# A change to a kernel

A Trainium2 kernel in raw Bass. Each change is traced through the code before it is run; then its result is given, and at the end why.

## The inputs

From the reference program:

~~~python
D_MODEL = 1024
BATCH = 1
SEQ = 256
DEPTH = 1
D_MIX = D_MODEL
D_POOL = D_MIX // 2
POOL_WINDOWS = (2, 4, 8, 16)
N_POOL_GROUPS = len(POOL_WINDOWS)
POOL_GROUP = D_POOL // N_POOL_GROUPS
D_ATTN = D_MIX - D_POOL
HEAD_DIM = 64
N_HEADS = D_ATTN // HEAD_DIM
DILATED_PATTERNS = ((128, 1), (512, 4), (2048, 16))
Q_BLOCK = 128
N_EXPERTS = 32
TOP_K = 4
D_EXPERT = D_MODEL
SWIGLU_LIMIT = 7.0
SWIGLU_ALPHA = 1.702
EPS = 1e-5
NEG_INF = -1e30
kernel_name = 'hybrid_pool_dilated_attn_moe'
_drawn_inputs = setup_inputs
def setup_inputs(seed: int = 0) -> dict:
    key = jax.random.key(seed)
    ks = jax.random.split(key, 14)
    f32 = jnp.float32
    d_in = D_POOL + 3 * D_ATTN
    nrm = lambda k, shape, scale: jax.random.normal(k, shape, f32) * scale
    return {
        'x': nrm(ks[0], (BATCH, SEQ, D_MODEL), 1.0),
        'g_mix': 1.0 + nrm(ks[1], (DEPTH, D_MODEL), 0.02),
        'w_in': nrm(ks[2], (DEPTH, D_MODEL, d_in), D_MODEL ** -0.5),
        'w_pool': nrm(ks[3], (DEPTH, N_POOL_GROUPS, POOL_GROUP, POOL_GROUP), POOL_GROUP ** -0.5),
        'pool_scale': 1.0 + nrm(ks[4], (DEPTH, D_POOL), 0.02),
        'w_out': nrm(ks[5], (DEPTH, D_MIX, D_MODEL), D_MIX ** -0.5),
        'g_ffn': 1.0 + nrm(ks[6], (DEPTH, D_MODEL), 0.02),
        'w_router': nrm(ks[7], (DEPTH, D_MODEL, N_EXPERTS), D_MODEL ** -0.5),
        'b_router': nrm(ks[8], (DEPTH, N_EXPERTS), 0.01),
        'w_gu': nrm(ks[9], (DEPTH, N_EXPERTS, D_MODEL, 2 * D_EXPERT), D_MODEL ** -0.5),
        'b_gu': nrm(ks[10], (DEPTH, N_EXPERTS, 2 * D_EXPERT), 0.01),
        'w_down': nrm(ks[11], (DEPTH, N_EXPERTS, D_EXPERT, D_MODEL), D_EXPERT ** -0.5),
        'b_down': nrm(ks[12], (DEPTH, N_EXPERTS, D_MODEL), 0.01),
        'g_final': 1.0 + nrm(ks[13], (D_MODEL,), 0.02),
    }
def setup_inputs(seed=0):
    import zlib
    import numpy as np
    out = dict(_drawn_inputs(seed))
    spreads = {}
    factors = {'b_gu': 8.0, 'b_down': 8.0, 'g_final': 2.745}
    for name, (base, spread) in spreads.items():
        noise = np.random.default_rng([zlib.crc32(name.encode()), seed]).standard_normal(out[name].shape)
        drawn = base * np.exp(spread * noise) if base else spread * noise
        out[name] = __import__('jax').numpy.asarray(drawn.astype(out[name].dtype))
    for name, factor in factors.items():
        out[name] = (out[name] * factor).astype(out[name].dtype)
    return out
~~~

## The kernel

This version passes the check below. Parts that the changes do not touch are left out, as marked.

~~~python
from contextlib import ExitStack
import concourse.bass as bass
import numpy as np
from concourse import mybir
F32 = mybir.dt.float32
F32R = mybir.dt.float32r
I32 = mybir.dt.int32
U32 = mybir.dt.uint32
ALU = mybir.AluOpType
ACT = mybir.ActivationFunctionType
AX = mybir.AxisListType
P = 128
T, D = 256, 1024
TT = T // P
DC = D // P
DP = 512
DA = 512
H, HD = 8, 64
WINDOWS = (2, 4, 8, 16)
PATTERNS = ((128, 1), (512, 4), (2048, 16))
E, K, FE = 32, 4, 1024
LIMIT, ALPHA, EPS = 7.0, 1.702, 1e-5
NEG = -1e30
SLOTS = 64
# ... lines 25 to 41 stand in the diff
def constants():
    c = np.zeros((P, N_CONST), np.float32)
    def put(name, a):
        lo, hi = _AT[name]
        c[:a.shape[0], lo:hi] = a
    r = np.arange(P)
    put("ident", np.eye(P))
    put("earlier", r[:, None] < r[None, :])
# ... lines 50 to 55 stand in the diff
    lncount = np.where(seen > 0, np.log(np.maximum(seen, 1)), NEG)
    put("lncount0", lncount[:P, :P])
    put("lncount1", lncount[P:])
    put("invcount", np.tile(np.concatenate([1.0 / np.minimum(np.arange(PAD) + 1.0, w) for w in WINDOWS]), (P, 1)))
    return c
def hybrid_layer(nc, x, g_mix, w_in, w_pool, pool_scale, w_out, g_ffn, w_router, b_router,
                 w_gu, b_gu, w_down, b_down, g_final, consts, out):
    KB = 1024
    with ExitStack() as ctx:
        def sem(name):
            return ctx.enter_context(nc.semaphore(name))
# ... lines 67 to 69 left out
        def at(name, shape, dt, off):
            size = 4
            for s in shape[1:]:
                size *= s
            assert off + size <= arena_bytes, (name, off, size)
            return nc.alloc_sbuf_tensor_at(name, shape, dt, offset=base + off)
# ... lines 76 to 83 stand in the diff
        actT = at("actT", [P, 2, DC, SLOTS], F32, 150 * KB)
        biased = at("biased", [P, DC, 2, SLOTS], F32, 154 * KB)
# ... lines 86 to 89 left out
        biasT = at("biasT", [P, 2 * DC, E], F32, 180 * KB)
        comb2 = at("comb2", [P, TT, P], F32, 182 * KB)
# ... lines 92 to 120 stand in the diff
        vau = at("vau", [P, TT, H, HD + 1], F32, 197 * KB)
        prT = at("prT", [P, 3 * H, P], F32, 168 * KB)
        bgu = at("bgu", [E, 2 * FE], F32, 150 * KB)
        junk2 = [at(f"junk2{t}", [P, D], F32, (192 * KB + 256, 188 * KB)[t]) for t in range(TT)]
        h2T = at("h2T", [P, DC, T], F32, 128 * KB)
# ... lines 126 to 128 left out
        def small(name, shape, dt=F32):
# ... lines 130 to 162 left out
        most = small("most", [P, 1])
        over = small("over", [P, 4])
        nover = small("nover", [P, 1])
        further = small("further", [P, 1], I32)
        cpair = small("cpair", [P, TT, 2])
        rpair = small("rpair", [P, TT, 2])
        assert top[0] <= 197 * KB + 4 * TT * H * (HD + 1)
# ... lines 170 to 173 left out
        def c_(name, rows=P):
            lo, hi = _AT[name]
            return cst[0:rows, lo:hi]
        def bc(ap, *dims):
# ... lines 178 to 184 stand in the diff
            sem("ident_loaded"), sem("const_loaded"), sem("vec_loaded"),
            [sem(f"wout_loaded{b}") for b in range(DC // 2)])
        wpool_loaded, router_loaded = sem("wpool_loaded"), sem("router_loaded")
        wout_high, wout_low, half_projected = sem("wout_high"), sem("wout_low"), sem("half_projected")
        bgu_loaded, bdown_loaded = sem("bgu_loaded"), sem("bdown_loaded")
        gT_loaded, gfin_loaded = sem("gT_loaded"), sem("gfin_loaded")
# ... lines 191 to 196 left out
        win_high, win_low, ymix_dve = (
            [sem(f"win_high{h}") for h in range(2)], [sem(f"win_low{h}") for h in range(2)], sem("ymix_dve"))
# ... lines 199 to 217 left out
        unit_used = sem("unit_used")
        biasT_ready, bias_added = sem("biasT_ready"), sem("bias_added")
        gu_copied, outputs_ready = sem("gu_copied"), sem("outputs_ready")
# ... lines 221 to 223 left out
            sem("first_disp"), sem("disp_ready"), sem("gated_ready"), sem("gathered"), sem("xT_ready"))
        pair_copied, disp_turned, dispT_ready = sem("pair_copied"), sem("disp_turned"), sem("dispT_ready")
# ... lines 226 to 233 stand in the diff
            sp.dma_start(cst[:, 0:P], consts[:, 0:P]).then_inc(ident_loaded, 16)
            for t in range(TT):
# ... lines 236 to 242 stand in the diff
            sp.dma_start(wrt[:], w_router[0].rearrange("(c p) e -> p c e", p=P)).then_inc(router_loaded, 16)
            sp.dma_start(brt[:], b_router.broadcast_to([P, E])).then_inc(router_loaded, 16)
            sp.dma_start(gT[:].rearrange("p (k r) -> p k r", r=4),
                         g_ffn.rearrange("a (k p r) -> p (a k) r", p=P, r=4)).then_inc(gT_loaded, 16)
            for b in range(DC // 2):
# ... lines 248 to 262 stand in the diff
            sp.wait_ge(win_used, 1)
# ... lines 264 to 316 stand in the diff
            sp.wait_ge(stored, 16 * TT)
        @block.gpsimd
        def _(pool):
            steps = [0]
            def link(ins):
                steps[0] += 1
                ins.then_inc(pool_step, 1)
                pool.wait_ge(pool_step, steps[0])
            pool.memset(vau[:, :, :, HD:HD + 1], 1.0).then_inc(pads_ready, 1)
            pool.wait_ge(rsb_turned, 1)
            pool.memset(uT[:, :, 0:PAD], 0.0).then_inc(pads_ready, 1)
# ... lines 328 to 333 left out
            pool.tensor_tensor(wsB[:, 3:4, 15:W], wsA[:, 3:4, 15:W], wsA[:, 3:4, 7:W - 8], ALU.add).then_inc(windows_summed, 1)
            pool.wait_ge(windows_summed, 1)
            for g, w in enumerate(WINDOWS):
                ins = pool.tensor_tensor(pooled[:, g, 0:PAD], (wsA, wsB)[g % 2][:, g, PAD:2 * PAD],
                                         c_("invcount")[:, g * PAD:(g + 1) * PAD], ALU.mult)
            link(ins)
            pool.wait_ge(means_ready, 1)
            pool.tensor_tensor(pooled[:], pooled[:], uT[:, :, PAD:W], ALU.subtract).then_inc(pooled_ready, 1)
            pool.wait_ge(projected, 3)
            pool.memset(comb2[:], 0.0).then_inc(comb2_zeroed, 1)
            pool.wait_ge(comb2_zeroed, 1)
# ... lines 345 to 351 stand in the diff
        @block.scalar
        def _(act):
            act.dma_start(vecs[0:DC, :], g_mix.rearrange("a (c p) -> (a c) p", p=P)).then_inc(vec_loaded, 16)
            act.dma_start(vecs[DC:DC + 4, :], pool_scale.rearrange("a (c p) -> (a c) p", p=P)).then_inc(vec_loaded, 16)
            act.dma_start(vecs[DC + 4:2 * DC + 4, :], g_ffn.rearrange("a (c p) -> (a c) p", p=P)).then_inc(vec_loaded, 16)
            act.wait_ge(ident_loaded, 16)
# ... lines 358 to 364 stand in the diff
                    ins = act.activation(hTh[:, c, :], ps[:, b, (c % 2) * T:(c % 2 + 1) * T], ACT.Copy,
# ... lines 366 to 388 left out
            act.activation(qT[:].rearrange("p c t -> p (c t)"), ps[:, 6:8, :].rearrange("p a b -> p (a b)"),
                           ACT.Copy).then_inc(q_ready, 1)
            def wout_part(c):
                if c % 2 == 0:
                    act.wait_ge(wout_loaded[c // 2], 16)
                act.activation(wouth[:, c, :], wout[:, c, :], ACT.Copy).then_inc(wout_high, 1)
# ... lines 395 to 411 left out
            for n in (0, 2, 4):
                act.wait_ge(probs_turned, n + 1)
                act.activation(prT[:, 4 * n:4 * n + 4, :].rearrange("p a b -> p (a b)"), ps[:, 4 + n % 4, :],
                               ACT.Copy).then_inc(prT_act, 1)
# ... lines 416 to 423 left out
            for b in range(2):
                act.activation(mixh[1][:, 2 * b:2 * b + 2, :].rearrange("p a b -> p (a b)"), ps[:, 6 + b, :],
                               ACT.Copy).then_inc(ymix_ready, 1)
# ... lines 427 to 434 left out
            def copy_turned(count, t, c, n, bank):
                act.wait_ge(h2_turned, count)
                act.activation(h2T[:, c:c + n, t * P:(t + 1) * P], ps[:, bank, 0:n * P].rearrange("p (c t) -> p c t", c=n),
                               ACT.Copy).then_inc(h2T_act, 1)
# ... lines 439 to 447 left out
            act.activation(junk2[1][:, 512:D], acc[:, 1, 512:D], ACT.Square, accum_out=ssqh[:, 1:2]).then_inc(squares, 1)
# ... lines 449 to 456 left out
            def gu_copy(e, half, used):
                act.wait_ge(unit_used, used)
                if not (isinstance(e, int) and e == 0):
                    act.wait_ge(gu_turned, e)
                act.activation(gu[:].rearrange("p (r q) -> p r q", r=8),
                               ps[:, GU[half]:GU[half] + 2, :].rearrange("p a b -> p (a b)").rearrange(
                                   "p (q r) -> p r q", r=8), ACT.Copy).then_inc(gu_copied, 1)
# ... lines 464 to 466 left out
            def y_copy(i, half, used):
                act.wait_ge(unit_used, used)
                if not isinstance(i, int):
                    act.wait_ge(scattered, i * 4)
# ... lines 471 to 477 stand in the diff
            def iteration(i, last):
                gu_copy(i * 2 + 1, 1, used(i, GU_U))
                sigmoid(i * 2 + 1)
                y_copy(i, 0, used(i, 6))
                if not last:
                    gu_copy(i * 2 + 2, 0, used(i, 10))
                    sigmoid(i * 2 + 2)
                    y_copy(i, 1, used(i, 12))
                else:
                    act.activation(scrap[:, 5:6], c_("ones")[:, 0:1], ACT.Sqrt)
                    act.wait_ge(unit_used, used(i, ITER_U - GU_U))
                    act.activation(ysc[0:SLOTS, 1, :], ps[0:SLOTS, Y[1], :], ACT.Copy).then_inc(outputs_ready, 1)
# ... lines 490 to 493 left out
            for t in range(TT):
                act.wait_ge(added, last_pair * 4 + 2 + TT + 2 * t)
# ... lines 496 to 501 left out
            act.activation(outs[:, 0, :], outs[:, 0, :], ACT.Copy, scale=rs[:, 0:1]).then_inc(out_ready[0], 1)
        @block.vector
        def _(dve):
            steps = [0]
            def link(ins):
                steps[0] += 1
                ins.then_inc(dve_step, 1)
                dve.wait_ge(dve_step, steps[0])
            dve.wait_ge(vec_turned, 1)
            dve.tensor_copy(vecT[:], ps[:, 7, 0:2 * DC + 4]).then_inc(vec_ready, 1)
# ... lines 512 to 518 stand in the diff
                for c in (2 * b, 2 * b + 1):
                    ins = dve.scalar_tensor_tensor(
                        out=hTl[:, c, :], in0=ps[:, b, (c % 2) * T:(c % 2 + 1) * T], scalar=vecT[:, c:c + 1],
                        in1=hTh[:, c, :].bitcast(F32), op0=ALU.mult, op1=ALU.subtract)
# ... lines 523 to 541 left out
            for c in range(DC):
                win_rest(1, c)
                if c == 4:
                    dve.wait_ge(rsb_turned, 1)
                    dve.tensor_copy(rsb[:], ps[:, 2, 0:T]).then_inc(rsb_ready, 1)
# ... lines 547 to 551 left out
            by_rstd(uT[:, :, PAD:W], 4).then_inc(u_ready, 1)
# ... lines 553 to 562 left out
            def mask_and_max(n, sm, bank, lncount, keys):
                dve.wait_ge(scores, n + 1)
                dve.scalar_tensor_tensor(
                    out=sm[:], in0=ps[:, bank:bank + H * keys // 512, :].rearrange("p a (b k) -> p (a b) k", k=keys),
                    scalar=rsq[:, 1 - n:2 - n], in1=bc(c_(lncount).rearrange("p (a k) -> p a k", a=1), P, H, keys),
                    op0=ALU.mult, op1=ALU.add).then_inc(masked, 1)
                dve.wait_ge(masked, n + 1)
                link(dve.tensor_reduce(mxs[:, n, :], sm[:], AX.X, ALU.max))
                dve.tensor_scalar(nmx[:, n, :], mxs[:, n, :], -1.0, None, ALU.mult).then_inc(max_ready, 1)
# ... lines 572 to 575 left out
            dve.tensor_scalar(vau[:, 0, :, 0:HD], ps[:, 2, :].rearrange("p (h d) -> p h d", h=H), rs[:, 0:1], None,
                              ALU.mult).then_inc(v_ready, 1)
# ... lines 578 to 603 left out
            def add_mixer(t, lo, hi, count):
                dve.wait_ge(projected, count)
# ... lines 606 to 608 left out
            def copy_turned(count, t, c, n, bank):
                dve.wait_ge(h2_turned, count)
                dve.tensor_copy(h2T[:, c:c + n, t * P:(t + 1) * P],
                                ps[:, bank, 0:n * P].rearrange("p (c t) -> p c t", c=n)).then_inc(h2T_dve, 1)
            def inverse_tile(t, count):
                dve.wait_ge(squares, count + 1)
# ... lines 615 to 635 left out
            def gather_copy(job, count):
                dve.wait_ge(gathered, count)
                dve.tensor_tensor(xT[:, 4 * job:4 * job + 4].rearrange("p c e s -> p c (e s)"),
                                  ps[:, M[job], :].rearrange("p (c s) -> p c s", c=4),
                                  bc(gT[:, 4 * job:4 * job + 4].rearrange("p (c a) -> p c a", a=1), P, 4, P),
                                  ALU.mult).then_inc(xT_ready, 1)
# ... lines 642 to 655 left out
            link(dve.tensor_tensor(ssq[:, 1:2], ssqh[:, 0:1], ssqh[:, 1:2], ALU.add))
            inverse_tile(1, 4)
            top(1)
            dve.tensor_scalar(nv1[:], v8[:, :, 0], -1.0, None, ALU.mult).then_inc(top_ready, 1)
            first_slots(1, ps[:, 3, 0:E]).then_inc(disp_ready, 1)
            dve.wait_ge(exp4_done, 2)
            link(dve.reciprocal(r4[:], s4[:]))
            link(dve.tensor_tensor(g4[:], e4[:], bc(r4[:].rearrange("p (t a) -> p t a", a=1), P, TT, K), ALU.mult))
            gather_copy(0, 1)
# ... lines 665 to 671 stand in the diff
                                   onehot[:].rearrange("p t k e -> p (t k) e"),
                                   bc(g4[:].rearrange("p t (k a) -> p (t k) a", a=1), P, TT * K, E), ALU.mult))
            link(dve.tensor_reduce(comb[:], weighted[:].rearrange("p t k e -> p t e k"), AX.X, ALU.add))
            dve.wait_ge(comb2_zeroed, 1)
            for h in range(2):
                ins = dve.tensor_copy(comb2[:, :, h * SLOTS:h * SLOTS + E], comb[:])
# ... lines 678 to 681 left out
            def build_gated(count):
                dve.wait_ge(pair_copied, count)
# ... lines 684 to 696 left out
            def next_round(e, count):
                dve.wait_ge(disp_ready, count)
                dve.wait_ge(pair_copied, count)
                dve.tensor_scalar(rank[:, :, bass.ds(e, 2)], rank[:, :, bass.ds(e, 2)], -float(SLOTS), None,
                                  ALU.add).then_inc(pair_taken, 1)
            dve.wait_ge(bgu_loaded, 16)
            for g in range(4):
                src = bgu[:].rearrange("e (h g q r) -> e g r h q", h=2, g=4, r=8)
                ins = dve.transpose(biasT[32 * g:32 * (g + 1)].rearrange("p (r h) e -> p r h e", h=2), src[:, g])
                ins.then_inc(biasT_ready, 1)
            dve.wait_ge(comb_ready, 1)
            pair_ranks(0)
# ... lines 709 to 715 stand in the diff
            def clip(n, e):
                dve.wait_ge(gu_turned, n + 1)
                dve.tensor_tensor(biased[:].rearrange("p m x s -> p (m x) s"), turned,
                                  bc(biasT[:, :, bass.ds(e, 1)], P, 2 * DC, SLOTS), ALU.add).then_inc(bias_added, 1)
# ... lines 720 to 722 left out
            def swiglu(e, half):
                dve.wait_ge(sig_done, e + 1)
                dve.tensor_tensor(sig[:], gate[:], sig[:], ALU.mult).then_inc(gsig_done, 1)
                dve.wait_ge(gsig_done, e + 1)
                dve.scalar_tensor_tensor(out=actT[:, half], in0=lin[:], scalar=1.0, in1=sig[:], op0=ALU.add,
                                         op1=ALU.mult).then_inc(act_ready, 1)
# ... lines 729 to 734 left out
            def iteration(i, last):
                swiglu(i * 2, 0)
                if not isinstance(i, int):
                    for job in range(4):
                        add_scattered(i, job)
                dve.wait_ge(disp_turned, i + 1)
                dve.tensor_copy(dispT[:].rearrange("p a t q -> p (a t q)"), ps[:, M[0], :]).then_inc(dispT_ready, 1)
                mine = 0 if isinstance(i, int) else dve.snap(pair_of(i) * 2)
                if not last:
                    dve.wait_ge(pair_taken, i + 1)
                    e = 2 if isinstance(i, int) else dve.snap(pair_of(i + 1) * 2)
                    build_disp(e)
                    pair_ranks(e)
                    build_gated(i + 2)
                    next_round(e, i + 2)
                    gather_copy(0, i * 2 + 3)
                    gather_copy(1, i * 2 + 4)
                clip(i * 2 + 1, mine + 1)
                swiglu(i * 2 + 1, 1)
                if not last:
                    clip(i * 2 + 2, e)
# ... lines 756 to 759 left out
            dve.wait_ge(unit_used, (last_pair + 1) * ITER_U)
            dve.wait_ge(scattered, last_pair * 4)
            dve.tensor_copy(ysc[SLOTS:P, 1, :], ps[SLOTS:P, Y[1], :]).then_inc(outputs_ready, 1)
            for job in range(4):
                dve.wait_ge(scattered, last_pair * 4 + (job + 1))
                part = acc[:, job // 2, (job % 2) * 512:(job % 2 + 1) * 512]
                dve.tensor_tensor(part, ps[:, job, :], part, ALU.add).then_inc(added, 1)
            dve.wait_ge(gfin_loaded, 16)
            inverse_tile(0, 2 * TT + 1)
            dve.wait_ge(added, last_pair * 4 + 4 + TT)
# ... lines 770 to 772 left out
            dve.tensor_scalar(outs[:, 1, :], outs[:, 1, :], rs[:, 1:2], None, ALU.mult).then_inc(out_ready[1], 1)
        @block.tensor
        def _(pe):
            def mm(out_, lhsT, rhs, start=True, stop=True, shared=False):
                return pe.matmul(out_, lhsT, rhs, start=start, stop=stop, skip_group_check=shared)
# ... lines 778 to 781 left out
            pe.transpose(ps[:, 7, 0:2 * DC + 4], vecs[:], c_("ident", 2 * DC + 4)[:, 0:2 * DC + 4]).then_inc(vec_turned, 1)
            for t in range(TT):
                pe.wait_ge(x_loaded[t], 16)
            for c in range(DC):
                for t in range(TT):
                    ins = pe.transpose(ps[:, c // 2, (c % 2) * T + t * P:(c % 2) * T + (t + 1) * P],
                                       acc[:, t, c * P:(c + 1) * P], c_("ident"))
                if c % 2:
                    ins.then_inc(x_turned, 1)
            def by_channel(c, bank, h, column):
                first, last = c == 0, c == DC - 1
# ... lines 793 to 809 stand in the diff
            pe.wait_ge(vec_ready, 1)
# ... lines 811 to 846 left out
            def project(t, n, chunks):
                tok, cols, o = slice(t * P, (t + 1) * P), slice(n * 512, (n + 1) * 512), ps[:, 2 * t + n, :]
# ... lines 849 to 854 left out
            def turn_probs(n):
                for j in range(4):
                    src = sm0[:, 4 * (n - 4) + j, :] if n >= 4 else sm1[:, 2 * n + j // 2, (j % 2) * P:(j % 2 + 1) * P]
# ... lines 858 to 873 left out
            def attend(tile, bank):
                for h in range(H):
                    s = (h % 2) * 4 + h // 2
                    out_ = ps[:, bank + h // 4, (h % 4) * (HD + 1):(h % 4 + 1) * (HD + 1)]
                    for kb in range(tile + 1):
                        src = 2 * s + kb if tile else 2 * H + s
# ... lines 880 to 932 left out
            mm(ps[:, 5, 0:E], c_("earlier"), mask[:, 0, :]).then_inc(ranked, 1)
# ... lines 934 to 947 left out
            mm(ps[:, 3, 0:E], c_("earlier"), mask[:, 1, :], start=False, shared=True).then_inc(ranked, 1)
            mm(ps[:, 5, 0:E], c_("ones"), mask[:, 0, :], stop=False)
            mm(ps[:, 5, 0:E], c_("ones"), mask[:, 1, :], start=False).then_inc(ranked, 1)
# ... lines 951 to 954 left out
            def gather(job):
                for c in range(4 * job, 4 * job + 4):
                    for t in range(TT):
                        ins = mm(ps[:, M[job], (c % 4) * P:(c % 4 + 1) * P],
# ... lines 959 to 975 stand in the diff
                pe.wait_ge(down_loaded[half][u], count * 16)
                for r in range(4):
                    m = 4 * u + r
# ... lines 979 to 985 stand in the diff
                for m in range(DC):
                    ins = pe.transpose(ps[:, M[m // 4], (m % 4) * P:(m % 4 + 1) * P],
                                       gu[:, m * P:(m + 1) * P], c_("ident"))
                ins.then_inc(gu_turned, 1)
            def scatter(t, biases):
                for h in range(2):
                    rows = slice(h * SLOTS, (h + 1) * SLOTS)
                    if biases:
# ... lines 994 to 998 left out
            for c in range(DC):
                pe.wait_ge(xT_ready, c // 4 + 1)
                gu_unit(0, c, c // 2, 1)
            pe.wait_ge(comb_ready, 1)
            for t in range(TT):
                ins = pe.transpose(ps[:, 4, t * P:(t + 1) * P], comb2[:, t, :], c_("ident"))
            ins.then_inc(comb_turned, 1)
# ... lines 1006 to 1016 stand in the diff
                    if k == 1 and not first:
                        pe.wait_ge(outputs_ready, i * 2)
                        if biases:
                            pe.wait_ge(bdown_loaded, 32)
                            pe.wait_ge(combT_ready, 1)
                        scatter(0, biases)
                    if k == 2 and not first:
                        pe.wait_ge(added, i * 4 - 4 + (TT + 2))
                        scatter(1, biases)
                    if k == 3:
                        if not first:
                            pe.wait_ge(added, i * 4 - 4 + (TT + 3))
                        pe.wait_ge(gated_ready, i + 1)
                        for a in range(2):
                            for t in range(TT):
                                ins = pe.transpose(ps[:, M[0], (2 * a + t) * P:(2 * a + t + 1) * P],
# ... lines 1033 to 1039 stand in the diff
                    gather(0)
                    if not first:
                        pe.wait_ge(added, i * 4 - 4 + (TT + 4))
                    gather(1)
                    pe.wait_ge(xT_ready, i * 2 + 4)
                else:
# ... lines 1046 to 1059 stand in the diff
                        turn_gu(i * 2 + 2)
                    if u == 0 and last:
                        pe.wait_ge(outputs_ready, i * 2 + 1)
                        last_scatter(0)
            def last_scatter(a):
                for t in range(TT):
                    for h in range(2):
                        rows = slice(h * SLOTS, (h + 1) * SLOTS)
# ... lines 1068 to 1081 stand in the diff
def kernel(**inputs):
    import concourse.bacc as bacc
# ... lines 1084 to 1086 left out
    for name in _INS + ["consts"]:
        a = np.ascontiguousarray(constants() if name == "consts" else inputs[name])
# ... lines 1089 to 1094 left out
~~~

## The check

Each version is built for the chip and then run in the instruction-level simulator with its race detector on. The run must end, and the outputs must be finite and agree with the reference within bounds. A version can fail by a data race, a semaphore race, a deadlock, NaN or inf, wrong values, a read of memory that it has not written, or a refusal by the build. The simulator fills memory that was never written with NaN and refuses most reads of bytes that still belong to an earlier tile. The race detector takes semaphore waits and drains, with what follows from them, as order. Queue order serves between TensorE's matmuls and transposes, except in the row-tile case below; on another engine it does not order a compute instruction's write after an earlier compute instruction's read, whatever the distance. It also counts as data races, when nothing orders them, two engines on one PSUM bank and 32-partition quadrant, reads included; two matmuls from different row tiles of one tiling mode into one bank and quadrant; and two Pool instructions in which different Q7 cores both read or both write the same 16 partitions, the cores being counted from each operand's start partition. A wait on an engine's compute instruction covers its earlier compute instructions. Most reads of SBUF or PSUM bytes last written under another tensor's name are refused, padding included.

## Change 1, to the kernel above

~~~diff
--- before.py
+++ after.py
@@ -25,17 +25,18 @@
 PAD = 16
 N_IN = DP + 3 * DA
 UW = 2048
-RAW = 8
-PLACE = (2, 3, 6, 7, 0, 1, 4, 5)
+RAW = 9
 HALF = N_IN // 2
 GU_U, DN_U = 4, 2
 EARLY = RAW - GU_U
 ITER_U = 2 * (GU_U + DN_U)
 PRE_U = GU_U
 PAIRS = E // 2
+ROUND_TRIPLES = (6, 5, 5, 0)
+MORE = sum(ROUND_TRIPLES)
 _AT, _n = {}, 0
 for _name, _w in (("ident", P), ("earlier", P), ("ones", P), ("slots", SLOTS), ("experts", E),
-                  ("limits", 4), ("lncount0", P), ("lncount1", 2 * P), ("invcount", 4 * PAD)):
+                  ("limits", 4), ("triples", 4), ("lncount0", P), ("lncount1", 2 * P), ("invcount", 4 * PAD)):
     _AT[_name] = (_n, _n + _w)
     _n += _w
 N_CONST = _n
@@ -50,6 +51,7 @@
     put("ones", np.ones((P, P)))
     put("slots", np.tile(np.arange(SLOTS) + 1, (P, 1)))
     put("experts", np.tile(np.arange(E), (P, 1)))
+    put("triples", np.tile(ROUND_TRIPLES, (P, 1)))
     put("limits", np.tile([SLOTS, 2 * SLOTS, 3 * SLOTS, T], (P, 1)))
     diff = np.arange(T)[:, None] - np.arange(T)[None, :]
     seen = sum(((diff >= 0) & (diff % d == 0) & (diff // d <= w // d)).astype(np.float32) for w, d in PATTERNS)
@@ -76,8 +78,8 @@
         W = PAD + T
         raw = at("raw", [P, RAW, 2, UW], F32, 0)
         acc = at("acc", [P, TT, D], F32, 160 * KB)
-        xT = at("xT", [P, DC, 2, SLOTS], F32, 136 * KB)
-        gu = at("gu", [P, FE], F32, 140 * KB)
+        xT = at("xT", [P, DC, 2, SLOTS], F32, 168 * KB)
+        gu = at("gu", [P, FE], F32, 172 * KB)
         gate = at("gate", [P, DC, SLOTS], F32, 144 * KB)
         lin = at("lin", [P, DC, SLOTS], F32, 146 * KB)
         sig = at("sig", [P, DC, SLOTS], F32, 148 * KB)
@@ -92,29 +94,29 @@
         h2 = at("h2", [P, TT, D], F32, 184 * KB)
         disp = at("disp", [P, TT, 2, SLOTS], F32, 192 * KB + 256)
         gated = at("gated", [P, TT, 2, 2, SLOTS], F32, 193 * KB + 256)
-        gfin = at("gfin", [P, D], F32, 128 * KB)
-        outs = at("outs", [P, TT, D], F32, 168 * KB)
+        gfin = at("gfin", [P, D], F32, 48 * KB)
+        outs = at("outs", [P, TT, D], F32, 52 * KB)
         junk3 = [at(f"junk3{t}", [P, D], F32, (184 + 4 * t) * KB) for t in range(TT)]
-        win = at("win", [P, 2, DC, HALF], F32, 0)
-        winl = at("winl", [P, 2, DC, HALF], F32R, 0)
-        winh = at("winh", [P, 2, DC, HALF], F32R, 64 * KB)
+        win = [at(f"win{h}", [P, DC, HALF], F32, (64, 0)[h] * KB) for h in range(2)]
+        winl = [at(f"winl{h}", [P, DC, HALF], F32R, (64, 0)[h] * KB) for h in range(2)]
+        winh = [at(f"winh{h}", [P, DC, HALF], F32R, (96, 32)[h] * KB) for h in range(2)]
         wout = at("wout", [P, DC, D], F32, 128 * KB)
         woutl = at("woutl", [P, DC, D], F32R, 128 * KB)
-        wouth = at("wouth", [P, DC, D], F32R, 64 * KB)
+        wouth = at("wouth", [P, DC, D], F32R, 96 * KB)
         hTh = at("hTh", [P, DC, T], F32R, 168 * KB)
         hTl = at("hTl", [P, DC, T], F32R, 176 * KB)
         junk = [at(f"junk{t}", [P, D], F32, (188 + 4 * t) * KB + 256) for t in range(TT)]
         diag = at("diag", [P, TT, P], F32, 184 * KB)
         vecs = at("vecs", [2 * DC + 4, P], F32, 196 * KB + 256)
-        pooled = at("pooled", [P, 4, T], F32, 4 * KB)
+        pooled = at("pooled", [P, 4, T], F32, 68 * KB)
         mixh = [at("mixh0", [P, DC // 2, T], F32R, 184 * KB), at("mixh1", [P, DC // 2, T], F32R, 168 * KB)]
         mixl = [at("mixl0", [P, DC // 2, T], F32R, 188 * KB), at("mixl1", [P, DC // 2, T], F32R, 172 * KB)]
-        wsA = at("wsA", [P, 4, W], F32, 8 * KB)
-        wsB = at("wsB", [P, 4, W], F32, 8 * KB + 16 * W)
-        sm1 = at("sm1", [P, H, 2 * P], F32, 16 * KB + 512)
+        wsA = at("wsA", [P, 4, W], F32, 72 * KB)
+        wsB = at("wsB", [P, 4, W], F32, 72 * KB + 16 * W)
+        sm1 = at("sm1", [P, H, 2 * P], F32, 80 * KB + 512)
         yat = at("yat", [P, TT, DA], F32, 180 * KB)
-        sm0 = at("sm0", [P, H, P], F32, 24 * KB + 512)
-        wpool = at("wpool", [P, 4, P], F32, 28 * KB + 512)
+        sm0 = at("sm0", [P, H, P], F32, 88 * KB + 512)
+        wpool = at("wpool", [P, 4, P], F32, 92 * KB + 512)
         uT = at("uT", [P, 4, W], F32, 184 * KB)
         qT = at("qT", [P, 4, T], F32, 188 * KB + 256)
         kT = at("kT", [P, 4, T], F32, 192 * KB + 256)
@@ -178,7 +180,9 @@
             return ap.broadcast_to(list(dims))
         x_loaded = [sem(f"x_loaded{t}") for t in range(TT)]
         gu_loaded = [[sem(f"gu_loaded{h}{u}") for u in range(2)] for h in range(2)]
-        gu_piece_loaded = [sem(f"gu_piece_loaded{k}") for k in range(GU_U)]
+        second_loaded, third_loaded, last_loaded = (
+            [sem(f"second_loaded{k}") for k in range(GU_U)], [sem(f"third_loaded{k}") for k in range(GU_U)],
+            [sem(f"last_loaded{k}") for k in range(GU_U)])
         down_loaded = [[sem(f"down_loaded{h}{u}") for u in range(DN_U)] for h in range(2)]
         win_loaded = [[sem(f"win_loaded{h}{c}") for c in range(DC)] for h in range(2)]
         ident_loaded, const_loaded, vec_loaded, wout_loaded = (
@@ -226,8 +230,10 @@
         scattered, added, pair_taken = sem("scattered"), sem("added"), sem("pair_taken")
         def pair_of(i):
             return i % PAIRS
-        def buffer(half, k):
-            return (half * ITER_U + PRE_U + k) % RAW
+        def buffer(j, third, k):
+            return (PRE_U + k if j is None else ITER_U + PRE_U + third * ITER_U + k) % RAW
+        def number(j, third):
+            return 0 if j is None else j * 3 + (third + 1)
         block = ctx.enter_context(nc.Block())
         @block.sync
         def _(sp):
@@ -236,7 +242,7 @@
                 sp.dma_start(acc[:, t, :], x[0, t * P:(t + 1) * P, :]).then_inc(x_loaded[t], 16)
             for h in range(2):
                 for c in range(DC):
-                    sp.dma_start(win[:, h, c, :], w_in[0, c * P:(c + 1) * P, h * HALF:(h + 1) * HALF]).then_inc(
+                    sp.dma_start(win[h][:, c, :], w_in[0, c * P:(c + 1) * P, h * HALF:(h + 1) * HALF]).then_inc(
                         win_loaded[h][c], 16)
                     if h == 0 and c == 1:
                         sp.dma_start(cst[:, P:N_CONST], consts[:, P:N_CONST]).then_inc(const_loaded, 16)
@@ -248,15 +254,15 @@
                 sp.dma_start(wout[:, 2 * b:2 * b + 2, :], w_out[0, 2 * b * P:2 * (b + 1) * P, :].rearrange(
                     "(c p) n -> p c n", p=P)).then_inc(wout_loaded[b], 16)
             def load_gu(e, u, s, half):
-                dst = raw[:, PLACE[s]:PLACE[s] + 2].rearrange("p b r n -> p (b r n)")
+                dst = raw[:, s:s + 2].rearrange("p b r n -> p (b r n)")
                 src = w_gu[0, bass.ds(e, 1), 4 * u * P:4 * (u + 1) * P, :].rearrange("a (p r) n -> p (a r n)", r=4)
                 sp.dma_start(dst, src).then_inc(gu_loaded[half][u], 16)
-            def load_gu_piece(e, k, s):
+            def load_gu_piece(e, k, s, loaded):
                 src = w_gu[0, bass.ds(e, 1), 4 * (k // 2) * P:4 * (k // 2 + 1) * P, :].rearrange("a (p r) n -> p (a r) n", r=4)
-                sp.dma_start(raw[:, PLACE[s]], src[:, 2 * (k % 2):2 * (k % 2) + 2, :]).then_inc(gu_piece_loaded[k], 16)
+                sp.dma_start(raw[:, s], src[:, 2 * (k % 2):2 * (k % 2) + 2, :]).then_inc(loaded[k], 16)
             def load_down(e, u, s, half):
                 src = w_down[0, bass.ds(e, 1), :, :].rearrange("a (p r) n -> p (a r) n", r=8)
-                sp.dma_start(raw[:, PLACE[s]].rearrange("p b (r n) -> p (b r) n", r=2),
+                sp.dma_start(raw[:, s].rearrange("p b (r n) -> p (b r) n", r=2),
                              src[:, 4 * u:4 * u + 4, :]).then_inc(down_loaded[half][u], 16)
             sp.wait_ge(u_summed, 1)
             sp.dma_start(wpool[:], w_pool[0].rearrange("g c d -> c g d")).then_inc(wpool_loaded, 16)
@@ -264,53 +270,61 @@
             for u in range(2):
                 load_gu(0, u, 2 * u, 0)
             sp.wait_ge(ypool_done, 1)
+            load_gu_piece(1, 0, 4, second_loaded)
             sp.wait_ge(probs_turned, 6)
-            load_gu(1, 0, 4, 1)
+            load_gu_piece(1, 1, 5, second_loaded)
             sp.wait_ge(half_projected, 1)
+            load_gu_piece(1, 2, 6, second_loaded)
             sp.wait_ge(projected, 3)
-            load_gu(1, 1, 6, 1)
+            load_gu_piece(1, 3, 7, second_loaded)
             sp.dma_start(bgu[:], b_gu[0]).then_inc(bgu_loaded, 16)
             sp.wait_ge(logits, 2)
-            sp.dma_start(gfin[:], g_final.rearrange("(a n) -> a n", a=1).broadcast_to([P, D])).then_inc(gfin_loaded, 16)
+            load_down(0, 0, RAW - 1, 0)
             sp.wait_ge(rounds_ready, 1)
-            last_two = sp.snap(sp.value_load(further[0:1, 0:1], min_val=0, max_val=T // SLOTS - 1) * (PAIRS // 2) + (PAIRS // 2 - 1))
+            triples = sp.snap(sp.value_load(further[0:1, 0:1], min_val=0, max_val=MORE) + 4)
             def free(i, k):
                 sp.wait_ge(unit_used, i * ITER_U + (PRE_U + k - RAW + 1))
-            def iteration(j, half, last, first=False):
-                i = j * 2 + half
+            def iteration(j, third, last=False, small=None, small_next=None):
+                i = number(j, third)
                 a = pair_of(i) * 2
                 nxt = pair_of(i + 1) * 2
-                for u in range(DN_U):
-                    free(i, GU_U + u)
-                    load_down(a, u, buffer(half, GU_U + u), 0)
-                at_ = GU_U + DN_U
-                if first:
-                    for k in range(GU_U):
-                        free(i, at_ + k)
-                        load_gu_piece(nxt, k, buffer(half, at_ + k))
-                elif not last:
-                    for u in range(2):
-                        free(i, at_ + 2 * u + 1)
-                        load_gu(nxt, u, buffer(half, at_ + 2 * u), 0)
+                def at_(k):
+                    return buffer(j, third, k)
+                def gate_up(e, first, half, loaded):
+                    if loaded is not None:
+                        for k in range(GU_U):
+                            free(i, first + k)
+                            load_gu_piece(e, k, at_(first + k), loaded)
+                    else:
+                        for u in range(2):
+                            free(i, first + 2 * u + 1)
+                            load_gu(e, u, at_(first + 2 * u), half)
+                def down(e, u, k, half):
+                    free(i, k)
+                    load_down(e, u, at_(k), half)
+                k = GU_U
+                down(a, 1, k + 1, 0)
+                k += DN_U
                 if not last:
-                    at_ += GU_U
-                for u in range(DN_U):
-                    free(i, at_ + u)
-                    load_down(a + 1, u, buffer(half, at_ + u), 1)
+                    gate_up(nxt, k, 0, small)
+                    k += GU_U
+                down(a + 1, 0, k, 1)
+                down(a + 1, 1, k + 1, 1)
                 if not last:
-                    for u in range(2):
-                        free(i, ITER_U + 2 * u + 1)
-                        load_gu(nxt + 1, u, buffer(half, ITER_U + 2 * u), 1)
-            iteration(0, 0, False, first=True)
+                    gate_up(nxt + 1, ITER_U, 1, small_next)
+                    down(nxt, 0, ITER_U + GU_U, 0)
+            iteration(None, 0, small=third_loaded)
             sp.wait_ge(bdown_zeroed, 1)
             for h in range(2):
                 sp.dma_start(bdown[h * SLOTS:h * SLOTS + E, :], b_down[0, :, h * 512:(h + 1) * 512]).then_inc(bdown_loaded, 16)
-            iteration(0, 1, False)
-            with sp.Fori(1, last_two) as j:
-                iteration(j, 0, False)
-                iteration(j, 1, False)
-            iteration(last_two, 0, False)
-            iteration(last_two, 1, True)
+            with sp.Fori(0, triples) as j:
+                for third in range(3):
+                    iteration(j, third)
+            iteration(triples, 0)
+            iteration(triples, 1, small_next=last_loaded)
+            iteration(triples, 2, last=True)
+            sp.wait_ge(unit_used, number(triples, 2) * ITER_U + PRE_U)
+            sp.dma_start(gfin[:], g_final.rearrange("(a n) -> a n", a=1).broadcast_to([P, D])).then_inc(gfin_loaded, 16)
             for t in (1, 0):
                 sp.wait_ge(out_ready[t], 1)
                 sp.dma_start(out[0, t * P:(t + 1) * P, :], outs[:, t, :]).then_inc(stored, 16)
@@ -345,7 +359,7 @@
             pool.wait_ge(comb_turned, 1)
             pool.memset(bdown[:], 0.0).then_inc(bdown_zeroed, 1)
             pool.wait_ge(rounds_ready, 1)
-            last_pair = pool.snap(pool.value_load(further[0:1, 0:1], min_val=0, max_val=T // SLOTS - 1) * PAIRS + (PAIRS - 1))
+            last_pair = pool.snap(pool.value_load(further[0:1, 0:1], min_val=0, max_val=MORE) * 3 + (PAIRS - 1))
             pool.wait_ge(gfin_loaded, 16)
             pool.wait_ge(added, last_pair * 4 + 2 + TT)
             pool.tensor_tensor(outs[:, 0, :], acc[:, 0, :], gfin[:], ALU.mult).then_inc(out_weighted, 1)
@@ -358,7 +372,7 @@
             act.activation(scrap[:, 0:1], c_("ident")[:, 0:1], ACT.Sqrt)
             def win_part(h, c):
                 act.wait_ge(win_loaded[h][c], 16)
-                act.activation(winh[:, h, c, :], win[:, h, c, :], ACT.Copy).then_inc(win_high[h], 1)
+                act.activation(winh[h][:, c, :], win[h][:, c, :], ACT.Copy).then_inc(win_high[h], 1)
             def turned_high(b):
                 act.wait_ge(x_turned, b + 1)
                 for c in (2 * b, 2 * b + 1):
@@ -471,7 +485,7 @@
                 act.activation(ysc[:, half, :], ps[:, Y[half], :], ACT.Copy).then_inc(outputs_ready, 1)
             gu_copy(0, 0, PRE_U)
             act.wait_ge(rounds_ready, 1)
-            last_pair = act.snap(act.value_load(further[0:1, 0:1], min_val=0, max_val=T // SLOTS - 1) * PAIRS + (PAIRS - 1))
+            last_pair = act.snap(act.value_load(further[0:1, 0:1], min_val=0, max_val=MORE) * 3 + (PAIRS - 1))
             sigmoid(0)
             def used(i, k):
                 return i * ITER_U + (PRE_U + k)
@@ -512,7 +526,7 @@
             dve.wait_ge(vec_ready, 1)
             def win_rest(h, c):
                 dve.wait_ge(win_high[h], c + 1)
-                dve.tensor_tensor(winl[:, h, c, :], win[:, h, c, :], winh[:, h, c, :].bitcast(F32),
+                dve.tensor_tensor(winl[h][:, c, :], win[h][:, c, :], winh[h][:, c, :].bitcast(F32),
                                   ALU.subtract).then_inc(win_low[h], 1)
             def turned_low(b):
                 dve.wait_ge(hTh_ready, b + 1)
@@ -665,7 +679,8 @@
             gather_copy(1, 2)
             dve.wait_ge(ranked, 3)
             link(dve.tensor_reduce(most[:], ps[:, 5, 0:E], AX.X, ALU.max))
-            link(dve.tensor_scalar(over[:], c_("limits"), most[:, 0:1], None, ALU.is_lt))
+            link(dve.scalar_tensor_tensor(out=over[:], in0=c_("limits"), scalar=most[:, 0:1], in1=c_("triples"),
+                                          op0=ALU.is_lt, op1=ALU.mult))
             link(dve.tensor_reduce(nover[:], over[:], AX.X, ALU.add))
             dve.tensor_copy(further[:], nover[:]).then_inc(rounds_ready, 1)
             link(dve.tensor_tensor(weighted[:].rearrange("p t k e -> p (t k) e"),
@@ -709,7 +724,7 @@
             build_gated(1)
             next_round(0, 1)
             dve.wait_ge(rounds_ready, 1)
-            last_pair = dve.snap(dve.value_load(further[0:1, 0:1], min_val=0, max_val=T // SLOTS - 1) * PAIRS + (PAIRS - 1))
+            last_pair = dve.snap(dve.value_load(further[0:1, 0:1], min_val=0, max_val=MORE) * 3 + (PAIRS - 1))
             dve.wait_ge(comb_turned, 1)
             dve.tensor_copy(combT[:], ps[:, 4, 0:T].rearrange("p (t q) -> p t q", t=TT)).then_inc(combT_ready, 1)
             turned = ps[:, M[0]:M[0] + 2, :].rearrange("p a (m s) -> p (a m) s", s=SLOTS)
@@ -793,17 +808,17 @@
                 for j in range(4):
                     o = ps[:, bank + j // 2, (j % 2) * T:(j % 2 + 1) * T]
                     cols = slice(column + j * P, column + (j + 1) * P)
-                    mm(o, winh[:, h, c, cols], hTh[:, c, :], start=first and j % 2 == 0, stop=False, shared=True)
-                    mm(o, winh[:, h, c, cols], hTl[:, c, :], start=False, stop=False, shared=True)
-                    ins = mm(o, winl[:, h, c, cols], hTh[:, c, :], start=False, stop=last, shared=True)
+                    mm(o, winh[h][:, c, cols], hTh[:, c, :], start=first and j % 2 == 0, stop=False, shared=True)
+                    mm(o, winh[h][:, c, cols], hTl[:, c, :], start=False, stop=False, shared=True)
+                    ins = mm(o, winl[h][:, c, cols], hTh[:, c, :], start=False, stop=last, shared=True)
                 return ins
             def by_token(c, h, column):
                 first, last = c == 0, c == DC - 1
                 for t in range(TT):
                     o, cols, tok = ps[:, 2 + t, :], slice(column, column + DA), slice(t * P, (t + 1) * P)
-                    mm(o, hTh[:, c, tok], winh[:, h, c, cols], start=first, stop=False)
-                    mm(o, hTh[:, c, tok], winl[:, h, c, cols], start=False, stop=False)
-                    ins = mm(o, hTl[:, c, tok], winh[:, h, c, cols], start=False, stop=last)
+                    mm(o, hTh[:, c, tok], winh[h][:, c, cols], start=first, stop=False)
+                    mm(o, hTh[:, c, tok], winl[h][:, c, cols], start=False, stop=False)
+                    ins = mm(o, hTl[:, c, tok], winh[h][:, c, cols], start=False, stop=last)
                 return ins
             for _ in range(10):
                 mm(ps[:, 5, 0:P], c_("ident"), c_("ident"))
@@ -959,17 +974,18 @@
                                  h2[:, t, c * P:(c + 1) * P],
                                  disp[:, t, :, :], start=t == 0, stop=t == TT - 1)
                 ins.then_inc(gathered, 1)
-            def gu_unit(half, c, s, count, pieces=False):
+            def gu_unit(half, c, s, count, pieces=None):
                 r = c % 2
-                if pieces and r == 0:
-                    pe.wait_ge(gu_piece_loaded[c // 2], 16)
-                elif not pieces and c % 4 == 0:
+                if pieces is not None:
+                    if r == 0:
+                        pe.wait_ge(pieces[c // 2], 16)
+                elif c % 4 == 0:
                     pe.wait_ge(gu_loaded[half][c // 4], count * 16)
                 for b in range(2):
                     for h in range(2):
                         col = h * FE + b * 512
                         ins = mm(ps[h * SLOTS:(h + 1) * SLOTS, GU[half] + b, :], xT[:, c, half, :],
-                                 raw[:, PLACE[s], r, col:col + 512], start=c == 0, stop=c == DC - 1)
+                                 raw[:, s, r, col:col + 512], start=c == 0, stop=c == DC - 1)
                 if r == 1:
                     ins.then_inc(unit_used, 1)
             def down_unit(half, u, s, count):
@@ -979,7 +995,7 @@
                     for h in range(2):
                         col = r % 2 * D + h * 512
                         ins = mm(ps[h * SLOTS:(h + 1) * SLOTS, Y[half], :], actT[:, half, m, :],
-                                 raw[:, PLACE[s], r // 2, col:col + 512], start=m == 0, stop=m == DC - 1)
+                                 raw[:, s, r // 2, col:col + 512], start=m == 0, stop=m == DC - 1)
                 ins.then_inc(unit_used, 1)
             def turn_gu(e):
                 pe.wait_ge(gu_copied, e + 1)
@@ -1006,11 +1022,11 @@
             pe.wait_ge(rounds_ready, 1)
             turn_gu(0)
             pe.wait_ge(biasT_ready, 4)
-            last_two = pe.snap(pe.value_load(further[0:1, 0:1], min_val=0, max_val=T // SLOTS - 1) * (PAIRS // 2) + (PAIRS // 2 - 1))
-            def iteration(j, half, last, first=False, biases=False):
-                i = j * 2 + half
+            triples = pe.snap(pe.value_load(further[0:1, 0:1], min_val=0, max_val=MORE) + 4)
+            def iteration(j, third, last, first=False, biases=False):
+                i = number(j, third)
                 for k in range(DC):
-                    gu_unit(1, k, buffer(half, k // 2), i + 1)
+                    gu_unit(1, k, buffer(j, third, k // 2), i, second_loaded if first else last_loaded if last else None)
                     if k == 1:
                         pe.wait_ge(gate_clipped, i * 2 + 1)
                         pe.wait_ge(up_clipped, i * 2 + 1)
@@ -1033,7 +1049,7 @@
                                                    gated[:, t, a, :, :].rearrange("p c s -> p (c s)"), c_("ident"))
                         ins.then_inc(disp_turned, 1)
                 pe.wait_ge(act_ready, i * 2 + 1)
-                down_unit(0, 0, buffer(half, 4), i + 1)
+                down_unit(0, 0, buffer(j, third, 4), i + 1)
                 if not last:
                     pe.wait_ge(disp_ready, i + 2)
                     pe.wait_ge(dispT_ready, i + 1)
@@ -1046,14 +1062,14 @@
                     pe.wait_ge(dispT_ready, i + 1)
                     pe.wait_ge(added, i * 4 - 4 + (TT + 4))
                 turn_gu(i * 2 + 1)
-                down_unit(0, 1, buffer(half, 5), i + 1)
+                down_unit(0, 1, buffer(j, third, 5), i + 1)
                 gap = GU_U if last else 0
                 if not last:
                     for k in range(DC):
-                        gu_unit(0, k, buffer(half, 6 + k // 2), i + 1, pieces=first)
+                        gu_unit(0, k, buffer(j, third, 6 + k // 2), i + 1, third_loaded if first else None)
                 pe.wait_ge(act_ready, i * 2 + 2)
                 for u in range(DN_U):
-                    down_unit(1, u, buffer(half, 10 + u - gap), i + 1)
+                    down_unit(1, u, buffer(j, third, 10 + u - gap), i + 1)
                     if u == 0 and not last:
                         pe.wait_ge(gate_clipped, i * 2 + 2)
                         pe.wait_ge(up_clipped, i * 2 + 2)
@@ -1068,14 +1084,14 @@
                         ins = mm(ps[:, 2 * t + h, :], dispT[rows, a, t, :], ysc[rows, a, :], start=a == 0, stop=a == 1)
                         if a == 1:
                             ins.then_inc(scattered, 1)
-            iteration(0, 0, False, first=True)
-            iteration(0, 1, False)
-            with pe.Fori(1, last_two) as j:
-                iteration(j, 0, False)
-                iteration(j, 1, False)
-            iteration(last_two, 0, False, biases=True)
-            iteration(last_two, 1, True)
-            pe.wait_ge(outputs_ready, last_two * 4 + 5)
+            iteration(None, 0, False, first=True)
+            with pe.Fori(0, triples) as j:
+                for third in range(3):
+                    iteration(j, third, False)
+            iteration(triples, 0, False)
+            iteration(triples, 1, False, biases=True)
+            iteration(triples, 2, True)
+            pe.wait_ge(outputs_ready, triples * 6 + 9)
             last_scatter(1)
 _INS = ["x", "g_mix", "w_in", "w_pool", "pool_scale", "w_out", "g_ffn", "w_router", "b_router",
         "w_gu", "b_gu", "w_down", "b_down", "g_final"]
~~~

### Trace

1. Hunks in order.
- `RAW` 8→9, `PLACE` removed; `ROUND_TRIPLES`, `MORE`=16, constant `triples`.
- `raw` covers 0–144 KB; `xT` 168, `gu` 172, `gfin` 48, `outs` 52 KB.
- `win`/`winl` halves at 64 and 0, `winh` at 96 and 32, `wouth` 96; `pooled`, `wsA`, `wsB`, `sm1`, `sm0`, `wpool` move up 64 KB.
- Semaphores `second_loaded`, `third_loaded`, `last_loaded`.
- `buffer(j, third, k)`, `number(j, third)`.
- SP: piece loads, early `load_down(0, 0, RAW - 1, 0)`, loop over triples, late `gfin` load.
- `last_pair` = further·3+15 on Pool, ACT, DVE.
- ACT, DVE, PE index `win[h]` lists.
- `over` = (limits < most)·triples.
- PE: `gu_unit` piece waits, new counts, new loop, final `outputs_ready` wait.

2. Loop counts. `further` is 0, 6, 11 or 16, so `last_pair` is 15, 33, 48 or 63. With further=0, `triples`=4: i=0, then the loop gives 1..12, then 13, 14, 15. In general number(triples,2)=3·further+15=`last_pair`. `triples * 6 + 9` = 33 against the old 7·4+5 = 33; both equal 2·`last_pair`+3. One extra round needs pairs up to 31; 32 and 33 repeat pairs 0, 1 with ranks lowered again by `next_round`, and `most` ≤ 128 leaves those slots empty. `biases=True` lands on i=`last_pair`−1, as before. The new `scalar_tensor_tensor` has two SBUF inputs and the pointer `most`, all from partition 0; shapes are [P,4].

3. Slot arithmetic. Unit n = 12i+4+k sits in slot n mod 9. For i=3j+third+1, 12i = 36j+12·third+12, and 36 ≡ 0 mod 9, so `buffer` equals n mod 9. `free(i,k)` waits `unit_used` ≥ n−8, meaning units 0..n−9 are finished; n−9 is the previous tenant.

4. Does a two-slot `load_gu` run past slot 8? It starts at k=6, 8 (half 0) and k=12, 14 (half 1). With base 4+12i mod 9:
- i≡0: base 4, starts 1, 3, 7, 0.
- i≡1: base 7, starts 4, 6, 1, 3.
- i≡2: base 1, starts 7, 0, 4, 6.
No start is 8. The largest slice is `7:9`. The wait `free(i, first + 2 * u + 1)` is taken for the later unit, which also covers the earlier.

5. SP order against PE, i=0. Units 0–3 go to slots 0–3, units 4–7 to slots 4–7, unit 8 (k=4) to slot 8, matching `buffer(None,0,4)`=8. Then k=5 (slot 0) waits ≥1, pieces k=6..9 wait ≥2..5, downs k=10, 11 wait ≥6, 7, gate/up k=13, 15 wait ≥9, 11, and `down(nxt, 0, 16, 0)` waits ≥12. That last is unit 20 = next iteration's k=4, slot 2 on both engines. Loads are issued in rising n, each waiting only on smaller units: no cycle. The `bdown` loads follow at unit_used ≥12, and PE needs them only at i=14. Last trip i=15: k=5, 6, 7 load slots 0, 1, 2; PE reads `10 + u - gap` = 6, 7.

6. Load semaphore counts.
- `gu_loaded[1]`: first increment now comes from SP i=0 (pair 1), so PE i waits 16·i; `gu_unit(1, ..., i, ...)` does that. The last pair uses `last_loaded`, once each, waited at 16.
- `gu_loaded[0]`: preload gives 16, which PE's prologue waits for. SP i=0 uses `third_loaded`. SP i=1 raises it to 32, SP i to 16(i+1). PE i waits 16(i+1): i=1 → 32. Consistent.
- `down_loaded[0][0]`: preload 16, SP i adds pair i+1; PE i waits 16(i+1). The next load on each semaphore is gated by `free` on a unit beyond the one that waited: unit 20's load needs units 0..11 done, including unit 8. Two DMAs are never in flight on one of these semaphores.

7. Early loads over mixer buffers.
- Slots 0–3 (0–64 KB) cover `win[1]`/`winl[1]` and `winh[1]`, the last half consumed; the wait `win_used` ≥1 precedes them. Its increment is left out.
- Slot 4 (64–80 KB): `pooled` 68–72, `wsA` 73728–78080, `wsB` 78080–82432. `sm1` starts at 82432, above 81920, so slot 4 misses it. The wait is `ypool_done`, downstream of `pooled_ready`, which follows the window sums.
- Slot 5 (80–96 KB): tail of `wsB`, `sm1`, `sm0` (90624–94720), `wpool` (94720–96768). Waits `ypool_done` and `probs_turned` ≥6 stand before it.
- Slots 6, 7 (96–128 KB): `wouth`, chunks 0–3 then 4–7, behind `half_projected` and `projected` ≥3. Which chunks each count covers is in left-out lines; the unchanged waits guarded the same halves of `wouth` when slots 6, 7 of `PLACE` mapped to 64–96 KB.
- Slot 8 (128–144 KB): `woutl` and `h2T` (128–136). The wait is `logits` ≥2, after the router matmuls on `h2T`, and PE's projection precedes the last of those in PE order.

8. Mixer-phase moves. `pooled`, `wsA`, `wsB`, `sm*` and `wpool` now lie on `win[0]`/`winl[0]`, the same half-0 bytes relative to their base. `wouth` lies on `winh[0]` instead of both `winh` halves' start: old 64–96 KB was half 0 of `winh`, so the relation is unchanged. `wpool` still loads behind `u_summed`.

9. `xT` at 168–172 KB and `gu` at 172–176 KB overlay `prT` (168–180), `mixh1` and `mixl1`. `gather_copy` waits `gathered`, a PE increment issued after attention and projection; a wait on it covers PE's earlier reads. `gu_copy(0, 0, PRE_U)` waits `unit_used` ≥4, later still. ACT's and DVE's writes to those bytes were waited on by those PE readers. `outs` has left 168 KB. Tensors of lines 86–89 are left out, so an overlap there cannot be tested.

10. `gfin` at 48–52 KB and `outs` at 52–60 KB lie in slot 3 (48–64 KB). For i=15 the base is 184, 184 mod 9 = 4; k=0..7 use slots 4, 5, 6, 7, 8, 0, 1, 2. Slot 3 last held unit 183. The wait `number(triples, 2) * ITER_U + PRE_U` = 184 covers units 0..183, and thereby that unit's DMA. `last_pair` is always a multiple of 3, so the base is always 4. Pool's `outs` write follows `gfin_loaded`; DVE waits `gfin_loaded` before its final steps; ACT only rescales `outs[:, 0]`. The DMA is issued after SP's last loads (wait ≥183) and needs nothing from the final phase.

11. Names. `raw` slots are each written under `raw` by DMA before PE reads them, whole 16 KB per piece or down unit. `win[h]`, `winl[h]` and `winh[h]` are written per chunk under their own names before use. Four piece semaphores become twelve.

12. Weighing. Slots, counts and loop bounds agree on SP, PE, ACT, DVE and Pool, and no printed line shows a fault. The riskiest new access is the `gfin` DMA into slot 3, closed by `sp.wait_ge(unit_used, number(triples, 2) * ITER_U + PRE_U)`; next is the slot-8 load over `h2T`, closed by `sp.wait_ge(logits, 2)`. The version is expected to pass.

Verdict before the run: it passes the check (chance of passing: 80 in 100).

### Result

The version failed with a semaphore race.

~~~text
SemaphoreRace: SP (I-657) increments semaphore 120:down_loaded10 from 240 to 256 and is not ordered after PE (I-3274)'s wait for it >= 240, which can be met by SP (I-589) (incremented it to 240) and also by this update: on hardware the wait may pass after either.
~~~

## Trying a fix

SP's increment of `down_loaded[1][0]` from 240 to 256 is its load in the last trip, i=15; PE's wait for 240 is that of trip 14. Trip 14's `down_unit(1, 0, ...)` is unit 12·14+4+10 = 182. The last trip skips four gate/up units, so its load has k=6 and is unit 190, only 8 later. `free(15, 6)` waits for 182, which covers units 0 to 181 and not PE's wait at unit 182. The line `RAW = 9` set this off: with 8 slots the same wait was for 183. `down_loaded[1][1]` has the same slip, units 183 and 191. Elsewhere a reused load semaphore has 12 units between uses. A repair must hold these two loads back one unit more, on SP, where the spacing shrinks; the ring of nine slots can stay.

~~~diff
--- before.py
+++ after.py
@@ -309,6 +309,8 @@
                     gate_up(nxt, k, 0, small)
                     k += GU_U
-                down(a + 1, 0, k, 1)
-                down(a + 1, 1, k + 1, 1)
+                for u in range(DN_U):
+                    if last:
+                        free(i, k + u + 1)
+                    down(a + 1, u, k + u, 1)
                 if not last:
                     gate_up(nxt + 1, ITER_U, 1, small_next)
~~~

In the last trip SP now waits for `unit_used` of 183 and 184 before the two loads. Those counts come from units 182 and 183, whose matmuls follow PE's waits for 240, so each increment to 256 is ordered after its wait. Units 182 and 183 need only loads issued earlier, so no cycle arises. Slots and counts stay as they were. The remaining risk is a fault in the final phase, such as `gfin` or `outs`, that this one hid. Chance of passing: 88 in 100.

The patched version passed the check.

The pass confirms the cure: each late load now follows PE's earlier wait, at the price of one unit less prefetch; the patched version was not run on a chip. "A repair must hold these two loads back one unit more" is too strict: on both engines, fresh semaphores for the last loads would do. "Elsewhere a reused load semaphore has 12 units between uses" misses `gu_loaded[0]`, first reused after 22.

## Why change 1 failed

An increment that a wait did not count is safe when ordered after the wait, or after the increments it counted. Before the change, eight slots gave the first. Nothing gives the second: the Trainium skill, "DMA: Bandwidth & Descriptors", says that with two DMAs in flight on one semaphore, early engine completions of the later can fill the count, so a chip could read a partly landed slot (not run; the window is narrow).

The trace in hindsight. Step 6 went wrong. It ran numbers for `gu_loaded` and `down_loaded[0][0]`, never for `down_loaded[1]`, then generalised: "The next load on each semaphore is gated by `free` on a unit beyond the one that waited" and "Two DMAs are never in flight on one of these semaphores." A down load of unit n is ordered only after unit n−9, so its semaphore's uses must lie at least 9 units apart.

Step 5 held the contrary fact, "PE reads `10 + u - gap` = 6, 7", but checked only slots. Step 12's "no printed line shows a fault" inherited the error.

Step 7 also misread the old code, which loaded both halves of the `wouth` bytes only after `projected` ≥3. A load behind `half_projected` alone is new, though the message does not concern it. The slot arithmetic of steps 3 and 4 holds.

To carry over. When a ring of buffers deepens and its free wait loosens, check for every reused load semaphore that the wait before each new DMA covers the consumer's previous wait on that semaphore, or the increments that this wait counted. Do this with numbers on the shortened last trip, where loads on one semaphore come closer together.
